# A change to a kernel

A Trainium2 kernel in Tile for eight cores. Each change is traced through the code before it is run; then its result is given, and at the end why.

## The inputs

From the reference program:

~~~python
D_MODEL = 2048
BATCH = 1
SEQ = 512
DEPTH = 1
MEM_LEN = 256
DA_HEADS = 4
DA_HEAD_DIM = 128
DA_V_DIM = 2 * DA_HEAD_DIM
RET_HEADS = 4
RET_QK_DIM = 128
RET_V_DIM = 256
MIX_WIDTH = DA_HEADS * DA_V_DIM + RET_HEADS * RET_V_DIM
COL_SIZES = (
    DA_HEADS * 2 * DA_HEAD_DIM,
    DA_HEADS * 2 * DA_HEAD_DIM,
    DA_HEADS * DA_V_DIM,
    RET_HEADS * RET_QK_DIM,
    RET_HEADS * RET_QK_DIM,
    RET_HEADS * RET_V_DIM,
    RET_HEADS * RET_V_DIM,
)
IN_COLS = sum(COL_SIZES)
XATTN_HEADS = 4
XATTN_HEAD_DIM = D_MODEL // XATTN_HEADS
D_FF = ((8 * D_MODEL + 3 * 256 - 1) // (3 * 256)) * 256
BLOCK = 128
CHUNK = 128
NORM_EPS = 1e-6
NEG_INF = -1e30
kernel_name = "hybrid_diffattn_retention_block"
_drawn_inputs = setup_float32
def setup_float32(seed: int = 0) -> dict:
    key = jax.random.key(0)
    ks = jax.random.split(key, 24)
    f32 = jnp.float32
    def w(k, shape, fan_in):
        return jax.random.normal(k, shape, f32) * fan_in ** -0.5
    def gain(k, shape):
        return 1.0 + 0.02 * jax.random.normal(k, shape, f32)
    return {
        "x": jax.random.normal(ks[0], (BATCH, SEQ, D_MODEL), f32),
        "mem": jax.random.normal(ks[1], (BATCH, MEM_LEN, D_MODEL), f32),
        "norm_mix_g": gain(ks[2], (DEPTH, D_MODEL)),
        "w_in": w(ks[3], (DEPTH, D_MODEL, IN_COLS), D_MODEL),
        "lambda_q1": 0.1 * jax.random.normal(ks[4], (DEPTH, DA_HEAD_DIM), f32),
        "lambda_k1": 0.1 * jax.random.normal(ks[5], (DEPTH, DA_HEAD_DIM), f32),
        "lambda_q2": 0.1 * jax.random.normal(ks[6], (DEPTH, DA_HEAD_DIM), f32),
        "lambda_k2": 0.1 * jax.random.normal(ks[7], (DEPTH, DA_HEAD_DIM), f32),
        "da_subln_g": gain(ks[8], (DEPTH, DA_V_DIM)),
        "w_o": w(ks[9], (DEPTH, MIX_WIDTH, D_MODEL), MIX_WIDTH),
        "norm_x_g": gain(ks[10], (DEPTH, D_MODEL)),
        "norm_mem_g": gain(ks[11], (DEPTH, D_MODEL)),
        "w_xq": w(ks[12], (DEPTH, D_MODEL, D_MODEL), D_MODEL),
        "w_xk": w(ks[13], (DEPTH, D_MODEL, D_MODEL), D_MODEL),
        "w_xv": w(ks[14], (DEPTH, D_MODEL, D_MODEL), D_MODEL),
        "w_xo": w(ks[15], (DEPTH, D_MODEL, D_MODEL), D_MODEL),
        "norm_ffn_g": gain(ks[16], (DEPTH, D_MODEL)),
        "w_gate": w(ks[17], (DEPTH, D_MODEL, D_FF), D_MODEL),
        "w_up": w(ks[18], (DEPTH, D_MODEL, D_FF), D_MODEL),
        "w_down": w(ks[19], (DEPTH, D_FF, D_MODEL), D_FF),
        "norm_f_g": gain(ks[20], (D_MODEL,)),
    }
def setup_float32(seed=0):
    import zlib
    import numpy as np
    out = dict(_drawn_inputs(seed))
    spreads = {}
    factors = {'lambda_q1': 6.996,
     'da_subln_g': 5.815,
     'norm_x_g': 8.0,
     'norm_mem_g': 8.0,
     'norm_ffn_g': 4.615,
     'norm_f_g': 2.872}
    for name, (base, spread) in spreads.items():
        noise = np.random.default_rng([zlib.crc32(name.encode()), seed]).standard_normal(out[name].shape)
        drawn = base * np.exp(spread * noise) if base else spread * noise
        out[name] = __import__('jax').numpy.asarray(drawn.astype(out[name].dtype))
    for name, factor in factors.items():
        out[name] = (out[name] * factor).astype(out[name].dtype)
    return out
def setup_inputs():
    return {k: jnp.asarray(v).astype(jnp.bfloat16) for k, v in setup_float32(0).items()}
~~~

## The kernel

This version passes the check below. Parts that the changes do not touch are left out, as marked.

~~~python
import math
import numpy as np
from concourse import mybir
import concourse.bass as bass
BF = mybir.dt.bfloat16
HF = mybir.dt.float16
F32 = mybir.dt.float32
I32 = mybir.dt.int32
ACT = mybir.ActivationFunctionType
ALU = mybir.AluOpType
AX = mybir.AxisListType
G8 = [list(range(8))]
C8 = ("core_a", "core_b", "hbm")
EPS = 1e-6
LAM_INIT = 0.8 - 0.6 * math.exp(-0.3 * 0)
def input_shard_spec():
    return {
        "w_o": (None, None, C8),
        "norm_x_g": (None, C8),
        "w_xq": (None, None, ("core_a", "core_b")),
        "w_xk": (None, None, ("core_a", "core_b")),
        "w_xv": (None, None, C8),
# ... lines 23 to 35 left out
    tab = np.zeros((8, 128, 1160), np.float32)
# ... lines 37 to 51 left out
def kernel(tc, ins, outs):
    nc = tc.nc
    V, S, P, T, Q = nc.vector, nc.scalar, nc.gpsimd, nc.tensor, nc.sync
# ... lines 55 to 57 left out
    pid = Q.partition_id()
    pid_a = S.partition_id()
    pid_t = T.partition_id()
    pid_v = V.partition_id()
    jt = (pid_t % 2) * 128
    jv = (pid_v % 2) * 128
    pairv = (pid_v // 2) * 2
    ET = mybir.EngineType
    with tc.sbuf_pool(name="sb", bufs=1) as sp, tc.sbuf_pool(name="wk", bufs=2) as wp, \
# ... lines 67 to 69 left out
        def big():
            return pp.tile([128, 512], F32, name="pb", tag="b")
        def fbank():
            return pf.tile([128, 512], F32, name="pfb", tag="f")
        def small(shape, dt):
            return pq.tile(shape, dt, name="pss", tag="s")
        def collective(srcs, dsts, pats, stream=None):
            with tc.collective(replica_groups=G8, shared_outs=[d for d in dsts], sems=1, stream=stream) as cc:
                (r,) = cc.sems
                tot = 0
                for s, d, pat in zip(srcs, dsts, pats):
                    tot += cc.remote_dma_broadcast_einops(d, s, remote_sem=r, repeat=pat)
                cc.wait_inc(r, tot, acquire=[d for d in dsts])
        xT = sp.tile([128, 16, 512], BF, name="xT", tag="C")
        xg = sp.tile([128, 16, 512], HF, name="xg", tag="U")
        W = sp.tile([128, 16, 768], BF, name="W", tag="A")
        xoT = sp.tile([128, 2, 512], BF, name="xoT")
        gm = sp.tile([128, 2, 16], BF, name="gm")
        wv = ins["w_in"][0].rearrange("(k p) c -> p k c", p=128)
        def load_w(eng, p, a, b):
            r, h = p // 4, p % 4
            for o, d, w in ((h * 256 + r * 5120, 0, 256), (1024 + h * 256 + r * (2560 - h * 128), 256, 128),
                            (1152 + h * 256 + r * (1920 - h * 128), 384, 128), (2048 + h * 256 + r * 2048, 512, 256)):
                eng.dma_start(out=W[:, a:b, d:d + w], in_=wv[:, a:b, bass.ds(o, w)])
        def load_x(a, b):
            Q.dma_start_transpose(out=xT[:, a:b, :], in_=x2d[:, a * 128:b * 128])
        lamr = sp.tile([1, 4, 128], BF, name="lamr")
        gsub = sp.tile([128, 2], BF, name="gsub")
        gxb = sp.tile([128, 4], BF, name="gxb")
        tab = sp.tile([128, 1024], F32, name="tab", tag="T2")
        biasT, decT = tab[:, 0:512], tab[:, 512:1024]
        idc = sp.tile([128, 136], F32, name="idc")
        idf, cst = idc[:, 0:128], idc[:, 128:136]
        load_x(0, 1)
        load_w(S, pid_a, 0, 1)
        Q.dma_start_transpose(out=gm[:, 0:1, :], in_=ins["norm_mix_g"][0].rearrange("(k p) -> k p", p=128))
        load_x(1, 2)
        load_w(S, pid_a, 1, 2)
        load_x(2, 4)
        load_w(Q, pid, 2, 4)
        load_x(4, 8)
        load_w(Q, pid, 4, 8)
        load_x(8, 16)
        load_w(Q, pid, 8, 12)
        load_w(Q, pid, 12, 16)
        for i, nm in enumerate(("lambda_q1", "lambda_k1", "lambda_q2", "lambda_k2")):
            P.dma_start(out=lamr[:, i, :], in_=ins[nm][0:1, :])
        P.dma_start(out=gsub[:], in_=ins["da_subln_g"][0].rearrange("(t p) -> p t", p=128))
        P.dma_start(out=gxb[:, 0:2], in_=ins["norm_x_g"][0].rearrange("(t p) -> p t", p=128))
        P.dma_start(out=gxb[:, 2:4], in_=ins["norm_ffn_g"][0].rearrange("(t p) -> p t", p=128))
        tabv = tab_d[bass.ds(pid * 128, 128), :]
        Q.dma_start(out=tab[:], in_=tabv[:, 0:1024])
        Q.dma_start(out=idc[:], in_=tabv[:, 1024:1160])
        memT = sp.tile([128, 16, 256], BF, name="memT", tag="G0")
        Q.dma_start_transpose(out=memT[:], in_=mem2d[:, :])
        Q.dma_start_transpose(out=gm[:, 1:2, :], in_=ins["norm_mem_g"][0].rearrange("(k p) -> k p", p=128))
        wvx = sp.tile([128, 16, 256], BF, name="wvx", tag="G1")
        Q.dma_start(out=wvx[:], in_=ins["w_xv"][0].rearrange("(k p) c -> p k c", p=128))
        wk = sp.tile([128, 16, 512], BF, name="wk", tag="D")
        wkv = ins["w_xk"][0].rearrange("(k p) c -> p k c", p=128)
        for a in (0, 8):
            Q.dma_start(out=wk[:, a:a + 8], in_=wkv[:, a:a + 8])
        WqT = sp.tile([128, 4, 2048], BF, name="WqT", tag="B")
        Q.dma_start_transpose(out=WqT[:], in_=ins["w_xq"][0])
        Q.dma_start_transpose(out=xoT[:], in_=x2d[:, bass.ds(pid * 256, 256)])
        wC = sp.tile([128, 2, 16, 256], BF, name="wC", tag="C")
        wo, wxo = wC[:, 0], wC[:, 1]
        paced = []
        def bulk(out, in_, depth=3):
            d = Q.dma_start(out=out, in_=in_)
            if len(paced) >= depth:
                tc.add_manual_dep(d.ins, paced[-depth].ins.name, mybir.DependencyInfo(
                    mybir.DependencyClass.Sync, mybir.DependencyReason.DATA), reason="prefetch depth")
            paced.append(d)
        for dst, nm in ((wo, "w_o"), (wxo, "w_xo")):
            src = ins[nm][0].rearrange("(k p) c -> p k c", p=128)
            for a in (0, 8):
                bulk(dst[:, a:a + 8], src[:, a:a + 8])
        ones = sp.tile([128, 128], F32, name="ones")
        V.memset(ones[:], 1.0)
        mean1 = sp.tile([128, 1], BF, name="mean1")
        V.memset(mean1[:], 1.0 / 2048.0)
        gmf = sp.tile([128, 2, 16], F32, name="gmf")
        V.tensor_copy(gmf[:, 0, :], gm[:, 0, :])
        def rsqrt(out, ms, w):
            m = wp.tile([128, 4], F32, name="nm", tag="nm")
            t = wp.tile([128, 4], F32, name="nt", tag="nt")
            m, t = m[:, 0:w], t[:, 0:w]
            V.tensor_scalar(m, ms, -0.5, -0.5 * EPS, ALU.mult, ALU.add)
            yield
            V.tensor_scalar(out.bitcast(I32), m.bitcast(I32), -0.5, 519526879.0, ALU.mult, ALU.add)
            yield
            for _ in range(2):
                if w == 1:
                    V.tensor_scalar(t, out, out, m, ALU.mult, ALU.mult)
                else:
                    V.tensor_tensor(t, out, out, ALU.mult)
                    yield
                    V.tensor_tensor(t, t, m, ALU.mult)
                yield
                V.scalar_tensor_tensor(out, t, 1.5, out, ALU.add, ALU.mult)
                yield
        def run(*gens):
            gens = list(gens)
            while gens:
                for g in list(gens):
                    try:
                        next(g)
                    except StopIteration:
                        gens.remove(g)
        def bcast(out, r, n, bank):
            dg = wp.tile([128, 4, 128], F32, name="dg", tag="bt", bufs=3)
            V.tensor_tensor(dg[:, 0:n], idf.unsqueeze(1).to_broadcast([128, n, 128]),
                            r.unsqueeze(2).to_broadcast([128, n, 128]), ALU.mult)
            for t in range(n):
                T.matmul(bank[:, t * 128:(t + 1) * 128], ones[:], dg[:, t], start=True, stop=True)
            S.copy(out, bank)
        pj = [big() for _ in range(4)] + [fbank() for _ in range(2)]
        acc = sp.tile([128, 2, 512], F32, name="acc", tag="T0")
        def square_group(src, width, a, n, col, first):
            sq = wp.tile([128, n, width], BF, name="sq", tag="rows", bufs=2)
# ... lines 191 to 207 left out
        def token_rms(ps, width, name):
            n = width // 128
            ms = sp.tile([128, n], F32, name="ms" + name)
            V.tensor_scalar(ms[:], ps[:], 1.0 / 2048.0, None, ALU.mult)
            r = sp.tile([128, n], F32, name="r" + name)
            run(rsqrt(r[:], ms[:], n))
            return r
        def scale_x(k):
            V.tensor_scalar(xg[:, k, :], xT[:, k, :], gmf[:, 0, k:k + 1], None, ALU.mult)
        def proj(k):
            for s in range(4):
                T.matmul(pj[s][:], W[:, k, s * 128:(s + 1) * 128], xg[:, k, :], start=(k == 0), stop=(k == 15))
            for t in range(4):
                T.matmul(pj[4 + t // 2][:, (t % 2) * 256:(t % 2) * 256 + 256], xg[:, k, t * 128:(t + 1) * 128],
                         W[:, k, 512:768], start=(k == 0 and t % 2 == 0), stop=(k == 15), skip_group_check=True)
        scale_x(0)
        proj(0)
        scale_x(1)
        proj(1)
        for k in (2, 3):
            scale_x(k)
        for k in (2, 3):
            proj(k)
        for k in range(4, 8):
            scale_x(k)
# ... lines 233 to 241 left out
        square_group(xT, 512, 12, 4, 0, False)
        proj(12)
        rx = token_rms(token_mean(512, 0), 512, "x")
        idh = sp.tile([128, 128], HF, name="idh")
        V.tensor_copy(idh[:], idf)
        gxf = sp.tile([128, 4], F32, name="gxf")
        V.tensor_copy(gxf[:], gxb[:])
        gda = sp.tile([128, 2], F32, name="gda")
        V.tensor_scalar(gda[:], gsub[:], cst[:, 3:4], None, ALU.mult)
        ltmp = sp.tile([1, 2, 128], F32, name="ltmp")
        ldot = sp.tile([1, 4], F32, name="ldot")
        for i in range(2):
            V.tensor_tensor_reduce(out=ltmp[:, i, :], in0=lamr[:, 2 * i, :], in1=lamr[:, 2 * i + 1, :],
                                   scale=1.0, scalar=0.0, op0=ALU.mult, op1=ALU.add, accum_out=ldot[:, i:i + 1])
        S.activation(ldot[:, 2:4], ldot[:, 0:2], ACT.Exp)
        lam1 = sp.tile([1, 1], F32, name="lam1")
        V.scalar_tensor_tensor(lam1[:], ldot[:, 2:3], LAM_INIT, ldot[:, 3:4], ALU.add, ALU.subtract)
        proj(13)
        lps = small([128, 1], F32)
        T.matmul(lps[:], ones[0:1, :], lam1[:], start=True, stop=True)
        coef = sp.tile([128, 2], F32, name="coef")
        V.tensor_copy(coef[:, 0:1], cst[:, 0:1])
        V.tensor_scalar(coef[:, 1:2], lps[:], cst[:, 4:5], None, ALU.mult)
        for k in range(14, 16):
            proj(k)
        rbx = sp.tile([128, 512], F32, name="rbx", tag="T5")
        bcast(rbx[:], rx, 4, small([128, 512], F32)[:])
        mg = memT[:].bitcast(HF)
        P.tensor_copy(gmf[:, 1, :], gm[:, 1, :])
        msq = [wp.tile([128, 8, 256], BF, name="msq%d" % g, tag="rows", bufs=2) for g in range(2)]
        for g in range(2):
            P.tensor_tensor(msq[g][:], memT[:, g * 8:g * 8 + 8, :], memT[:, g * 8:g * 8 + 8, :], ALU.mult)
            for k in range(g * 8, g * 8 + 8):
                P.tensor_scalar(mg[:, k, :], memT[:, k, :], gmf[:, 1, k:k + 1], None, ALU.mult)
        qk = sp.tile([128, 3, 512], HF, name="qk", tag="QK")
        q0, k0t, k1t = qk[:, 0], qk[:, 1], qk[:, 2]
        cv = sp.tile([128, 4, 512], HF, name="cv", tag="T3")
        c01 = cv[:, 0:2, :]
        vv = cv[:, 2:4, :].rearrange("p a (b f) -> p (a b) f", b=2)
        Fg = sp.tile([128, 2, 512], F32, name="Fg", tag="T1")
        def evacuate(hf):
            h = slice(hf * 256, hf * 256 + 256)
            V.scalar_tensor_tensor(k1t[:, h], pj[3][:, h], 128 ** -0.5, rbx[:, h], ALU.mult, ALU.mult)
            kr = wp.tile([128, 256], HF, name="kr", tag="on")
            S.activation(kr[:], k1t[:, h], ACT.Copy, scale=cst[:, 1:2])
            yield
            V.tensor_tensor(c01[:, 0, h], pj[0][:, h], rbx[:, h], ALU.mult)
            yield
            V.tensor_tensor(k0t[:, h], pj[2][:, h], rbx[:, h], ALU.mult)
            yield
            V.scalar_tensor_tensor(q0[:, h], c01[:, 0, h], cst[:, 2:3], kr[:], ALU.mult, ALU.add)
            yield
            V.tensor_tensor(c01[:, 1, h], pj[1][:, h], rbx[:, h], ALU.mult)
            yield
        def values(hf):
            for t in range(2 * hf, 2 * hf + 2):
                S.activation(vv[:, t, :], pj[4 + t // 2][:, (t % 2) * 256:(t % 2) * 256 + 256], ACT.Copy,
                             scale=rx[:, t:t + 1])
                yield
        ths = [None, None]
        def gate_tanh(hf):
            th = ths[hf] = wp.tile([128, 2, 256], HF, name="th", tag="th", bufs=1)
            S.activation(th[:], c01[:, :, hf * 256:hf * 256 + 256], ACT.Tanh, scale=0.5)
        def gate_mul(hf):
            h = slice(hf * 256, hf * 256 + 256)
            V.scalar_tensor_tensor(ths[hf][:], ths[hf][:], 1.0, c01[:, :, h], ALU.add, ALU.mult)
            for c in range(2):
                S.activation(Fg[:, c, h], ths[hf][:, c, :], ACT.Identity, scale=cst[:, 5:6], bias=gda[:, c:c + 1])
        xvT = sp.tile([128, 2, 256], BF, name="xvT")
        xvall = sp.tile([128, 8, 2, 256], BF, name="xvall", tag="G1")
        xkT = sp.tile([128, 4, 128], HF, name="xkT")
        M = sp.tile([128, 16, 128], HF, name="M", tag="M")
        N = sp.tile([128, 8, 256], BF, name="N", tag="N")
        rbm = sp.tile([128, 256], F32, name="rbm")
        def fill_rm():
            ps = small([128, 2], F32)
            for g in range(2):
                for k in range(8):
                    for t in range(2):
                        T.matmul(ps[:, t:t + 1], msq[g][:, k, t * 128:(t + 1) * 128], mean1[:],
                                 start=(g == 0 and k == 0 and t == 0), stop=(g == 1 and k == 7), skip_group_check=True)
                yield
            rm = sp.tile([128, 2], F32, name="rm")
            msm = sp.tile([128, 2], F32, name="msm")
            V.tensor_copy(msm[:], ps[:])
            run(rsqrt(rm[:], msm[:], 2))
            bcast(rbm[:], rm, 2, small([128, 256], F32)[:])
            yield
        def fill_xv():
            banks = [fbank(), fbank()]
            for c in range(2):
                for k in range(16):
                    T.matmul(banks[c][:, 0:256], wvx[:, k, c * 128:(c + 1) * 128], mg[:, k, :], start=(k == 0), stop=(k == 15))
                    if k % 4 == 3:
                        yield
            yield from fill_rm()
            for c in range(2):
                V.tensor_tensor(xvT[:, c, :], banks[c][:, 0:256], rbm[:], ALU.mult)
        def fill_xk():
            for c in range(4):
                ps = fbank()
                for k in range(16):
                    T.matmul(ps[:, 0:128], wk[:, k, c * 128:(c + 1) * 128], mg[:, k, bass.ds(jt, 128)],
                             start=(k == 0), stop=(k == 15))
                    if k % 8 == 7:
                        yield
                V.tensor_tensor(xkT[:, c, :], ps[:, 0:128], rbm[:, bass.ds(jv, 128)], ALU.mult)
        def fill_m():
            for g in range(4):
                ps = fbank()
                for d in range(4):
                    for c in range(4):
                        T.matmul(ps[:, d * 128:(d + 1) * 128], WqT[:, c, (g * 4 + d) * 128:(g * 4 + d + 1) * 128],
                                 xkT[:, c, :], start=(c == 0), stop=(c == 3))
                    if d % 2:
                        yield
                S.copy(M[:, g * 4:g * 4 + 4, :], ps[:].rearrange("p (d k) -> p d k", d=4))
        def fill_n():
            for h in range(4):
                for j in range(2):
                    ps = fbank()
                    for c in range(4):
                        T.matmul(ps[:, 0:256], xvall[:, 2 * h + c // 2, c % 2, j * 128:(j + 1) * 128],
                                 wxo[:, 4 * h + c, :], start=(c == 0), stop=(c == 3))
                    V.tensor_copy(N[:, 2 * h + j, :], ps[:, 0:256])
                    yield
        def chain(*gens):
            for g in gens:
                yield from g
        done = set()
        def mark(name):
            done.add(name)
            return
            yield
        fillers = chain(fill_xv(), mark("xv"), fill_xk(), fill_m(), mark("m"), fill_n(), mark("n"))
        def fill_to(name):
            while name not in done:
                next(fillers, None)
        def fill(n):
            for _ in range(n):
                next(fillers, None)
        mixed = [sp.tile([128, 2, 256], HF, name="mixed%d" % i) for i in range(2)]
        mixall = [sp.tile([128, 8, 2, 256], HF, name="mixall%d" % i, tag="G%d" % (2 + i)) for i in range(2)]
        hs = [dict() for _ in range(4)]
        def score(i):
            n = (i + 1) * 128
            qs = slice(i * 128, (i + 1) * 128)
            d = hs[i]
            if i < 2:
                b = small([128, 2, 256], F32)
                d["s"] = [b[:, 0, 0:n], b[:, 1, 0:n]]
            else:
                d["s"] = [big()[:, 0:n], big()[:, 0:n]]
            T.matmul(d["s"][0], q0[:, qs], k0t[:, 0:n], start=True, stop=True)
            T.matmul(d["s"][1], c01[:, 1, qs], k1t[:, 0:n], start=True, stop=True)
        def soft(i):
            n = (i + 1) * 128
            u0 = 384 - i * 128
            d = hs[i]
            st = d["st"] = wp.tile([128, 8], F32, name="st", tag="st")
            d["e"] = []
            for c in range(2):
                bt = wp.tile([128, 512], F32, name="bt", tag="bt", bufs=3)
                V.tensor_tensor_reduce(out=bt[:, 0:n], in0=d["s"][c], in1=biasT[:, u0:u0 + n], scale=-1.0,
                                       scalar=3.0e38, op0=ALU.add, op1=ALU.min, accum_out=st[:, c:c + 1])
                e = wp.tile([128, 512], HF, name="e%d" % c, tag="e%d" % c)
                S.activation(e[:, 0:n], bt[:, 0:n], ACT.Exp, bias=st[:, c:c + 1], scale=-1.0,
                             accum_out=st[:, 4 + c:5 + c])
                d["e"].append(e)
                yield
            td = d["td"] = wp.tile([128, 512], HF, name="td", tag="A")
            V.tensor_tensor(td[:, 0:n], d["s"][0], decT[:, u0:u0 + n], ALU.mult)
            yield
        def combine(i):
            d = hs[i]
            st = d["st"]
            V.reciprocal(st[:, 6:8], st[:, 4:6])
            yield
            V.tensor_tensor(st[:, 6:8], st[:, 6:8], coef[:], ALU.mult)
            yield
            dg = d["dg"] = wp.tile([128, 2, 128], HF, name="dgh", tag="dgh")
            for c in range(2):
                V.tensor_scalar(dg[:, c], idh[:], st[:, 6 + c:7 + c], None, ALU.mult)
                yield
        def flip(i):
            d = hs[i]
            pt = small([128, 4, 128], F32)
            for b in range(i + 1):
                bs = slice(b * 128, (b + 1) * 128)
                T.matmul(pt[:, b, :], d["td"][:, bs], idh[:], start=True, stop=False)
                for c in range(2):
                    T.matmul(pt[:, b, :], d["e"][c][:, bs], d["dg"][:, c], start=False, stop=(c == 1))
            AT = d["AT"] = wp.tile([128, 4, 128], HF, name="AT", tag="AT")
            S.copy(AT[:, 0:i + 1, :], pt[:, 0:i + 1, :])
        def weigh(i):
            d = hs[i]
            op = d["op"] = big()
            for b in range(i + 1):
                T.matmul(op[:, 0:256], d["AT"][:, b, :], vv[:, b, :], start=(b == 0), stop=(b == i))
            jk = wp.tile([128, 256], BF, name="jk", tag="jk", bufs=1)
            d["so"] = wp.tile([128, 2], F32, name="so", tag="so")
            S.activation(jk[:], op[:, 0:256], ACT.Square, scale=1.0 / 16.0, accum_out=d["so"][:, 0:1])
        def normal(i):
            so = hs[i]["so"]
            return rsqrt(so[:, 1:2], so[:, 0:1], 1)
        def finish_on(i):
            d = hs[i]
            on = d["on"] = wp.tile([128, 256], HF, name="on", tag="on")
            S.activation(on[:], d["op"][:, 0:256], ACT.Copy, scale=d["so"][:, 1:2])
        def finish_mix(i):
            on = hs[i]["on"]
            pm = small([128, 2, 128], HF)
            for c in range(2):
                T.transpose(pm[:, c, :], on[:, c * 128:(c + 1) * 128], idh[:])
            V.tensor_tensor(mixed[i // 2][:, :, (i % 2) * 128:(i % 2) * 128 + 128], pm[:],
                            Fg[:, :, i * 128:(i + 1) * 128], ALU.mult)
        def heads_out(hf):
            collective([mixed[hf][:]], [mixall[hf][:]], ["R p c f -> S p R c f"], stream=hf)
        run(evacuate(0), values(0))
        score(0)
        score(1)
        run(soft(0))
        gate_tanh(0)
        run(soft(1), combine(0))
        flip(0)
        run(evacuate(1))
        score(2)
        run(combine(1))
        weigh(0)
        flip(1)
        run(values(1))
        run(soft(2), normal(0))
        finish_on(0)
        weigh(1)
        score(3)
        run(combine(2))
        gate_mul(0)
        fill(1)
        finish_mix(0)
        run(soft(3), normal(1))
        flip(2)
        finish_on(1)
        gate_tanh(1)
        weigh(2)
        fill(1)
        run(combine(3), normal(2))
        finish_mix(1)
        heads_out(0)
        flip(3)
        gate_mul(1)
        finish_on(2)
        fill(1)
        weigh(3)
        finish_mix(2)
        fill(1)
        run(normal(3))
        finish_on(3)
        fill(2)
        finish_mix(3)
        heads_out(1)
        fill(8)
        fill_to("xv")
        collective([xvT[:]], [xvall[:]], ["R p c f -> S p R c f"])
        wgt = sp.tile([128, 16, 704], BF, name="wgt", tag="A")
        wup = sp.tile([128, 16, 704], BF, name="wup", tag="U")
        wgu = [wgt, wup]
        for a in range(0, 16, 2):
            for i, nm in enumerate(("w_gate", "w_up")):
                bulk(wgu[i][:, a:a + 2, :], ins[nm][0].rearrange("(k p) c -> p k c", p=128)[:, a:a + 2, :])
        gfb = sp.tile([128, 256], BF, name="gfb")
        Q.dma_start(out=gfb[:], in_=ins["norm_f_g"][:].partition_broadcast(128))
        x1 = sp.tile([128, 2, 512], F32, name="x1", tag="T0")
        x2 = sp.tile([128, 2, 512], F32, name="x2", tag="T1")
        x2b = sp.tile([128, 2, 512], BF, name="x2b", tag="T5")
        def hilo(pl, o, ms, n):
            V.tensor_copy(pl[:, o:o + n], ms)
            V.tensor_tensor(pl[:, o + n:o + 2 * n], ms, pl[:, o:o + n], ALU.subtract)
        def residual(hf, banks, res, xt, gcol, name, dt):
            ts = slice(hf * 256, hf * 256 + 256)
            pl = wp.tile([128, 516], dt, name="pl" + name, tag="pl")
            sq = wp.tile([128, 2, 256], BF, name="sq" + name, tag="rows", bufs=2)
# ... lines 523 to 527 left out
            for t in range(2):
                for c in range(2):
                    T.matmul(ps[:, t:t + 1], sq[:, c, t * 128:(t + 1) * 128], mean1[:], start=(c == 0), stop=(c == 1))
            hilo(pl, 512, ps[:], 2)
            return pl
        def half_stats(every, name):
            ms = wp.tile([128, 2], F32, name="hss" + name, tag="hss")
            V.tensor_reduce(ms[:], every[:, :, 512:516].rearrange("p r (h t) -> p t r h", h=2), AX.XY, ALU.add)
            r = sp.tile([128, 2], F32, name="hr" + name)
            run(rsqrt(r[:], ms[:], 2))
            return r
        x1all = [sp.tile([128, 8, 516], HF, name="x1all%d" % i, tag=("D" if i == 0 else "G0")) for i in range(2)]
        PTall = [sp.tile([128, 8, 256], HF, name="PTall%d" % i, tag="T%d" % (2 + i)) for i in range(2)]
        x2all = [sp.tile([128, 8, 516], BF, name="x2all%d" % i, tag=("G2" if i == 0 else "G0")) for i in range(2)]
        def out_proj(hf):
            banks = [big(), big()]
            for c in range(2):
                for k in range(16):
                    T.matmul(banks[c][:, 0:256], wo[:, k, c * 128:(c + 1) * 128], mixall[hf][:, k // 2, k % 2, :],
                             start=(k == 0), stop=(k == 15))
            pl = residual(hf, [b[:, 0:256] for b in banks], xoT, x1, 0, "a", HF)
            collective([pl[:]], [x1all[hf][:]], ["R p f -> S p R f"], stream=hf)
        cs = [dict() for _ in range(2)]
        def cross_scores(hf):
            d = cs[hf]
            ps = big()[:, 0:256].rearrange("p (t k) -> p t k", t=2)
            for t in range(2):
                for k in range(16):
                    T.matmul(ps[:, t, :], x1all[hf][:, k // 2, (k % 2) * 256 + t * 128:(k % 2) * 256 + t * 128 + 128],
                             M[:, k, :], start=(k == 0), stop=(k == 15))
            r1 = half_stats(x1all[hf], "a%d" % hf)
            rs = sp.tile([128, 2, 2], F32, name="rs%d" % hf)
            V.tensor_scalar(rs[:, 0, :], r1[:], 512 ** -0.5, None, ALU.mult)
            V.tensor_scalar(rs[:, 1, :], r1[:], -(512 ** -0.5), None, ALU.mult)
            sm = d["sm"] = sp.tile([128, 2, 2], F32, name="sm%d" % hf)
            nm = sp.tile([128, 2], F32, name="nm%d" % hf)
            V.tensor_reduce(nm[:], ps, AX.X, ALU.max)
            V.tensor_tensor(sm[:, 0, :], nm[:], rs[:, 1, :], ALU.mult)
            E = d["E"] = wp.tile([128, 2, 128], F32, name="E%d" % hf, tag="f1k", bufs=4)
            for t in range(2):
                S.activation(E[:, t, :], ps[:, t, :], ACT.Exp, bias=sm[:, 0, t:t + 1], scale=rs[:, 0, t:t + 1],
                             accum_out=sm[:, 1, t:t + 1])
            d["all"] = sp.tile([128, 8, 4], F32, name="small_all%d" % hf)
            collective([sm[:].rearrange("p a t -> p (a t)")], [d["all"][:]], ["R p f -> S p R f"], stream=hf)
        def cross_merge(hf):
            d = cs[hf]
            pr = sp.tile([128, 2, 4], F32, name="pr%d" % hf)
            V.tensor_copy(pr[:], d["all"][:, bass.ds(pairv, 2), :])
            mn = sp.tile([128, 2], F32, name="mn%d" % hf)
            V.tensor_tensor(mn[:], pr[:, 0, 0:2], pr[:, 1, 0:2], ALU.min)
            dm = sp.tile([128, 3, 2], F32, name="dm%d" % hf)
            for j in range(2):
                V.tensor_tensor(dm[:, j, :], mn[:], pr[:, j, 0:2], ALU.subtract)
            V.tensor_tensor(dm[:, 2, :], mn[:], d["sm"][:, 0, :], ALU.subtract)
            em = sp.tile([128, 3, 2], F32, name="em%d" % hf)
            S.activation(em[:], dm[:], ACT.Exp)
            V.tensor_tensor(em[:, 0:2, :], em[:, 0:2, :], pr[:, :, 2:4], ALU.mult)
            V.tensor_tensor(em[:, 0, :], em[:, 0, :], em[:, 1, :], ALU.add)
            V.reciprocal(em[:, 0, :], em[:, 0, :])
            V.tensor_tensor(em[:, 2, :], em[:, 2, :], em[:, 0, :], ALU.mult)
            Pn = sp.tile([128, 2, 128], HF, name="Pn%d" % hf)
            pt = small([128, 2, 128], HF)
            for t in range(2):
                V.tensor_scalar(Pn[:, t, :], d["E"][:, t, :], em[:, 2, t:t + 1], None, ALU.mult)
                T.transpose(pt[:, t, :], Pn[:, t, :], idh[:])
            PT = sp.tile([128, 2, 128], HF, name="PT%d" % hf)
            V.tensor_copy(PT[:], pt[:])
            collective([PT[:].rearrange("p t f -> p (t f)")], [PTall[hf][:]], ["R p f -> S p R f"], stream=hf)
        def cross_out(hf):
            ts = slice(hf * 256, hf * 256 + 256)
            banks = [big(), big()]
            for c in range(2):
                for k in range(8):
                    T.matmul(banks[c][:, 0:256], N[:, k, c * 128:(c + 1) * 128], PTall[hf][:, k, :],
                             start=(k == 0), stop=(k == 7))
            pl = residual(hf, [b[:, 0:256] for b in banks], x1, x2, 2, "b", BF)
            collective([pl[:]], [x2all[hf][:]], ["R p f -> S p R f"], stream=hf)
            V.tensor_copy(x2b[:, :, ts], x2[:, :, ts])
        out_proj(0)
        fill(2)
        out_proj(1)
        fill_to("m")
        cross_scores(0)
        fill(4)
        cross_merge(0)
        cross_scores(1)
        fill(4)
        cross_merge(1)
        fill_to("n")
        cross_out(0)
        cross_out(1)
        wdA = sp.tile([128, 32, 256], BF, name="wdA", tag="B")
        wdB = sp.tile([128, 12, 256], BF, name="wdB", tag="G1")
        def wd(k):
            return wdA[:, k, :] if k < 32 else wdB[:, k - 32, :]
        wdv = ins["w_down"][0].rearrange("(r q) c -> r q c", q=704)
        for r in range(8):
            src = wdv[r, 0:640, :].rearrange("(t p) c -> p t c", p=128)
            if r < 6:
                bulk(out=wdA[:, r * 5:r * 5 + 5, :], in_=src)
            elif r == 6:
                bulk(out=wdA[:, 30:32, :], in_=src[:, 0:2, :])
                bulk(out=wdB[:, 0:3, :], in_=src[:, 2:5, :])
            else:
                bulk(out=wdB[:, 3:8, :], in_=src)
        for r in range(8):
            bulk(out=wdB[(r % 2) * 64:(r % 2) * 64 + 64, 8 + r // 2, :], in_=wdv[r, 640:704, :])
        haD = sp.tile([128, 2, 8, 2, 256], BF, name="haD", tag="D")
        hC = sp.tile([128, 8192], BF, name="hC", tag="C")
        hG = sp.tile([128, 8, 2, 256], BF, name="hG", tag="G2")
# ... lines 638 to 640 left out
        hst = [sp.tile([64, 8, 256], BF, name="hst%d" % i, tag="G3") for i in range(2)]
        hpkt = sp.tile([128, 2, 4, 256], BF, name="hpkt", tag="N")
        rb2t = sp.tile([128, 2, 256], F32, name="rb2t", tag="QK")
        hpk = [hpkt[:, 0], hpkt[:, 1]]
        wgx = sp.tile([128, 16, 128], BF, name="wgx", tag="M")
        for i in range(2):
            P.tensor_copy(wgx[:, :, i * 64:(i + 1) * 64], wgu[i][:, :, 640:704])
        hid = [[wp.tile([128, 2, 256], BF, name="hid0", tag="hid", bufs=3), wp.tile([128, 2, 256], BF, name="hid1", tag="hid", bufs=3),
                wp.tile([128, 1, 256], BF, name="hidc", tag="hidc")] for _ in range(2)]
        hid2 = [wp.tile([64, 256], BF, name="hid2", tag="hid2") for _ in range(2)]
        def row_norm(hf):
            bcast(rb2t[:, hf], half_stats(x2all[hf], "b%d" % hf), 2, small([128, 256], F32)[:])
        def xk(hf, k):
            return x2all[hf][:, k // 2, (k % 2) * 256:(k % 2) * 256 + 256]
        def swiglu(pg, pu, rg, ru, n, dst):
            gs = wp.tile([n, 256], F32, name="gs", tag="f1k", bufs=4)
            us = wp.tile([n, 256], F32, name="us", tag="f1k", bufs=4)
            sg = wp.tile([n, 256], F32, name="sg", tag="f1k", bufs=4)
            V.tensor_tensor(gs[:], pg, rg, ALU.mult)
            S.activation(sg[:], gs[:], ACT.Tanh, scale=0.5)
            V.scalar_tensor_tensor(us[:], pu, 0.5, ru, ALU.mult, ALU.mult)
            V.scalar_tensor_tensor(sg[:], sg[:], 1.0, gs[:], ALU.add, ALU.mult)
            V.tensor_tensor(dst, sg[:], us[:], ALU.mult)
        def hidden(hf, t):
            banks = [big(), big()]
            for i in range(2):
                for k in range(16):
                    T.matmul(banks[i][:, 0:256], wgu[i][:, k, t * 128:(t + 1) * 128], xk(hf, k), start=(k == 0), stop=(k == 15))
            if hf == 0 and t == 0:
                row_norm(0)
            if hf == 0 and t == 3:
                row_norm(1)
            rb2 = rb2t[:, hf]
            swiglu(banks[0][:, 0:256], banks[1][:, 0:256], rb2, rb2, 128, hid[hf][t // 2][:, t % 2, :])
            if t == 1 or t == 3:
                collective([hid[hf][t // 2][:]], [hall[hf][t // 2]], ["R p c f -> S p R c f"])
        def hidden_last(hf):
            ph = big()
            for k in range(16):
                T.matmul(ph[:, 0:256], wgx[:, k, :], xk(hf, k), start=(k == 0), stop=(k == 15))
            rb2 = rb2t[:, hf]
            swiglu(ph[0:64, 0:256], ph[64:128, 0:256], rb2[0:64, :], rb2[64:128, :], 64, hid2[hf][:])
            collective([hid[hf][2][:], hid2[hf][:]], [hall[hf][2], hst[hf][:]], ["R p c f -> S p R c f", "R p f -> S p R f"])
        def repack(hf):
            for e in range(2):
                S.copy(hpk[hf][e * 64:(e + 1) * 64],
                       hst[hf][:].rearrange("p (i e) f -> p i e f", e=2)[:, :, e, :])
        for hf in range(2):
            for t in range(5):
                hidden(hf, t)
                if hf == 1 and t == 1:
                    repack(0)
            hidden_last(hf)
        x3 = [None] * 4
        def down(tt):
            hf, t = tt // 2, tt % 2
# ... lines 697 to 707 left out
            pl = wp.tile([128, 258], BF, name="plf", tag="plf")
            jk = wp.tile([128, 256], BF, name="jkf", tag="jk", bufs=1)
            fs = wp.tile([128, 1], F32, name="fs", tag="fs")
# ... lines 711 to 713 left out
            x3[tt] = wp.tile([128, 8, 258], BF, name="x3", tag="rows", bufs=2)
            collective([pl[:]], [x3[tt][:]], ["R p f -> S p R f"], stream=t)
        def store(tt):
            ss = wp.tile([128, 2], F32, name="fss", tag="fss")
            V.tensor_reduce(ss[:, 0:1], x3[tt][:, :, 256:258], AX.XY, ALU.add)
            run(rsqrt(ss[:, 1:2], ss[:, 0:1], 1))
            ot = sp.tile([128, 8, 256], BF, name="ot", tag="T0")
# ... lines 721 to 734 left out
~~~

## The check

Each version is built for the chip and then run in the instruction-level simulator with its race detector on. The run must end, and the outputs must be finite and agree with the reference within bounds. A version can fail by a data race, a semaphore race, a deadlock, NaN or inf, wrong values, a read of memory that it has not written, or a refusal by the build. The simulator fills memory that was never written with NaN and refuses most reads of bytes that still belong to an earlier tile. Tile gives a tile its slot at its first write; tiles of one tag take their slots in the order in which the code first writes them, while other ready work may be reordered; a deadlock over slots is found when the kernel is built.

## Change 1, to the kernel above

~~~diff
--- before.py
+++ after.py
@@ -96,7 +96,8 @@
         lamr = sp.tile([1, 4, 128], BF, name="lamr")
         gsub = sp.tile([128, 2], BF, name="gsub")
         gxb = sp.tile([128, 4], BF, name="gxb")
-        tab = sp.tile([128, 1024], F32, name="tab", tag="T2")
+        tcv = sp.tile([128, 2064], F32, name="tcv", tag="T2")
+        tab = tcv[:, 0:1024]
         biasT, decT = tab[:, 0:512], tab[:, 512:1024]
         idc = sp.tile([128, 136], F32, name="idc")
         idf, cst = idc[:, 0:128], idc[:, 128:136]
@@ -106,7 +107,7 @@
         load_x(1, 2)
         load_w(S, pid_a, 1, 2)
         load_x(2, 4)
-        load_w(Q, pid, 2, 4)
+        load_w(S, pid_a, 2, 4)
         load_x(4, 8)
         load_w(Q, pid, 4, 8)
         load_x(8, 16)
@@ -118,13 +119,11 @@
         P.dma_start(out=gxb[:, 0:2], in_=ins["norm_x_g"][0].rearrange("(t p) -> p t", p=128))
         P.dma_start(out=gxb[:, 2:4], in_=ins["norm_ffn_g"][0].rearrange("(t p) -> p t", p=128))
         tabv = tab_d[bass.ds(pid * 128, 128), :]
-        Q.dma_start(out=tab[:], in_=tabv[:, 0:1024])
+        Q.dma_start(out=tab, in_=tabv[:, 0:1024])
         Q.dma_start(out=idc[:], in_=tabv[:, 1024:1160])
         memT = sp.tile([128, 16, 256], BF, name="memT", tag="G0")
         Q.dma_start_transpose(out=memT[:], in_=mem2d[:, :])
         Q.dma_start_transpose(out=gm[:, 1:2, :], in_=ins["norm_mem_g"][0].rearrange("(k p) -> k p", p=128))
-        wvx = sp.tile([128, 16, 256], BF, name="wvx", tag="G1")
-        Q.dma_start(out=wvx[:], in_=ins["w_xv"][0].rearrange("(k p) c -> p k c", p=128))
         wk = sp.tile([128, 16, 512], BF, name="wk", tag="D")
         wkv = ins["w_xk"][0].rearrange("(k p) c -> p k c", p=128)
         for a in (0, 8):
@@ -134,6 +133,7 @@
         Q.dma_start_transpose(out=xoT[:], in_=x2d[:, bass.ds(pid * 256, 256)])
         wC = sp.tile([128, 2, 16, 256], BF, name="wC", tag="C")
         wo, wxo = wC[:, 0], wC[:, 1]
+        wvx = sp.tile([128, 16, 256], BF, name="wvx", tag="G1")
         paced = []
         def bulk(out, in_, depth=3):
             d = Q.dma_start(out=out, in_=in_)
@@ -141,7 +141,7 @@
                 tc.add_manual_dep(d.ins, paced[-depth].ins.name, mybir.DependencyInfo(
                     mybir.DependencyClass.Sync, mybir.DependencyReason.DATA), reason="prefetch depth")
             paced.append(d)
-        for dst, nm in ((wo, "w_o"), (wxo, "w_xo")):
+        for dst, nm in ((wo, "w_o"), (wvx, "w_xv"), (wxo, "w_xo")):
             src = ins[nm][0].rearrange("(k p) c -> p k c", p=128)
             for a in (0, 8):
                 bulk(dst[:, a:a + 8], src[:, a:a + 8])
@@ -220,6 +220,14 @@
             for t in range(4):
                 T.matmul(pj[4 + t // 2][:, (t % 2) * 256:(t % 2) * 256 + 256], xg[:, k, t * 128:(t + 1) * 128],
                          W[:, k, 512:768], start=(k == 0 and t % 2 == 0), stop=(k == 15), skip_group_check=True)
+        ltmp = sp.tile([1, 2, 128], F32, name="ltmp")
+        ldot = sp.tile([1, 4], F32, name="ldot")
+        for i in range(2):
+            V.tensor_tensor_reduce(out=ltmp[:, i, :], in0=lamr[:, 2 * i, :], in1=lamr[:, 2 * i + 1, :],
+                                   scale=1.0, scalar=0.0, op0=ALU.mult, op1=ALU.add, accum_out=ldot[:, i:i + 1])
+        S.activation(ldot[:, 2:4], ldot[:, 0:2], ACT.Exp)
+        lam1 = sp.tile([1, 1], F32, name="lam1")
+        V.scalar_tensor_tensor(lam1[:], ldot[:, 2:3], LAM_INIT, ldot[:, 3:4], ALU.add, ALU.subtract)
         scale_x(0)
         proj(0)
         scale_x(1)
@@ -248,34 +256,32 @@
         V.tensor_copy(gxf[:], gxb[:])
         gda = sp.tile([128, 2], F32, name="gda")
         V.tensor_scalar(gda[:], gsub[:], cst[:, 3:4], None, ALU.mult)
-        ltmp = sp.tile([1, 2, 128], F32, name="ltmp")
-        ldot = sp.tile([1, 4], F32, name="ldot")
-        for i in range(2):
-            V.tensor_tensor_reduce(out=ltmp[:, i, :], in0=lamr[:, 2 * i, :], in1=lamr[:, 2 * i + 1, :],
-                                   scale=1.0, scalar=0.0, op0=ALU.mult, op1=ALU.add, accum_out=ldot[:, i:i + 1])
-        S.activation(ldot[:, 2:4], ldot[:, 0:2], ACT.Exp)
-        lam1 = sp.tile([1, 1], F32, name="lam1")
-        V.scalar_tensor_tensor(lam1[:], ldot[:, 2:3], LAM_INIT, ldot[:, 3:4], ALU.add, ALU.subtract)
-        proj(13)
-        lps = small([128, 1], F32)
-        T.matmul(lps[:], ones[0:1, :], lam1[:], start=True, stop=True)
-        coef = sp.tile([128, 2], F32, name="coef")
-        V.tensor_copy(coef[:, 0:1], cst[:, 0:1])
-        V.tensor_scalar(coef[:, 1:2], lps[:], cst[:, 4:5], None, ALU.mult)
-        for k in range(14, 16):
+        mg = memT[:].bitcast(HF)
+        msq = [wp.tile([128, 8, 256], BF, name="msq%d" % g, tag="rows", bufs=2) for g in range(2)]
+        V.tensor_copy(gmf[:, 1, :], gm[:, 1, :])
+        for g in range(2):
+            S.activation(msq[g][:], memT[:, g * 8:g * 8 + 8, :], ACT.Square)
+            for k in range(g * 8, g * 8 + 8):
+                V.tensor_scalar(mg[:, k, :], memT[:, k, :], gmf[:, 1, k:k + 1], None, ALU.mult)
+        for k in range(13, 16):
             proj(k)
         rbx = sp.tile([128, 512], F32, name="rbx", tag="T5")
         bcast(rbx[:], rx, 4, small([128, 512], F32)[:])
-        mg = memT[:].bitcast(HF)
-        P.tensor_copy(gmf[:, 1, :], gm[:, 1, :])
-        msq = [wp.tile([128, 8, 256], BF, name="msq%d" % g, tag="rows", bufs=2) for g in range(2)]
+        lps = small([128, 3], F32)
+        T.matmul(lps[:, 0:1], ones[0:1, :], lam1[:], start=True, stop=True)
         for g in range(2):
-            P.tensor_tensor(msq[g][:], memT[:, g * 8:g * 8 + 8, :], memT[:, g * 8:g * 8 + 8, :], ALU.mult)
-            for k in range(g * 8, g * 8 + 8):
-                P.tensor_scalar(mg[:, k, :], memT[:, k, :], gmf[:, 1, k:k + 1], None, ALU.mult)
+            for k in range(8):
+                for t in range(2):
+                    T.matmul(lps[:, 1 + t:2 + t], msq[g][:, k, t * 128:(t + 1) * 128], mean1[:],
+                             start=(g == 0 and k == 0 and t == 0), stop=(g == 1 and k == 7), skip_group_check=True)
+        coef = sp.tile([128, 2], F32, name="coef")
+        V.tensor_copy(coef[:, 0:1], cst[:, 0:1])
+        V.tensor_scalar(coef[:, 1:2], lps[:, 0:1], cst[:, 4:5], None, ALU.mult)
+        msm = sp.tile([128, 2], F32, name="msm")
+        V.tensor_copy(msm[:], lps[:, 1:3])
         qk = sp.tile([128, 3, 512], HF, name="qk", tag="QK")
         q0, k0t, k1t = qk[:, 0], qk[:, 1], qk[:, 2]
-        cv = sp.tile([128, 4, 512], HF, name="cv", tag="T3")
+        cv = tcv[:, 1024:2048].bitcast(HF).rearrange("p (a f) -> p a f", a=4)
         c01 = cv[:, 0:2, :]
         vv = cv[:, 2:4, :].rearrange("p a (b f) -> p (a b) f", b=2)
         Fg = sp.tile([128, 2, 512], F32, name="Fg", tag="T1")
@@ -313,18 +319,9 @@
         M = sp.tile([128, 16, 128], HF, name="M", tag="M")
         N = sp.tile([128, 8, 256], BF, name="N", tag="N")
         rbm = sp.tile([128, 256], F32, name="rbm")
-        def fill_rm():
-            ps = small([128, 2], F32)
-            for g in range(2):
-                for k in range(8):
-                    for t in range(2):
-                        T.matmul(ps[:, t:t + 1], msq[g][:, k, t * 128:(t + 1) * 128], mean1[:],
-                                 start=(g == 0 and k == 0 and t == 0), stop=(g == 1 and k == 7), skip_group_check=True)
-                yield
+        def mem_rms():
             rm = sp.tile([128, 2], F32, name="rm")
-            msm = sp.tile([128, 2], F32, name="msm")
-            V.tensor_copy(msm[:], ps[:])
-            run(rsqrt(rm[:], msm[:], 2))
+            yield from rsqrt(rm[:], msm[:], 2)
             bcast(rbm[:], rm, 2, small([128, 256], F32)[:])
             yield
         def fill_xv():
@@ -334,18 +331,17 @@
                     T.matmul(banks[c][:, 0:256], wvx[:, k, c * 128:(c + 1) * 128], mg[:, k, :], start=(k == 0), stop=(k == 15))
                     if k % 4 == 3:
                         yield
-            yield from fill_rm()
             for c in range(2):
                 V.tensor_tensor(xvT[:, c, :], banks[c][:, 0:256], rbm[:], ALU.mult)
         def fill_xk():
+            ps = fbank()[:].rearrange("p (c k) -> p c k", c=4)
             for c in range(4):
-                ps = fbank()
                 for k in range(16):
-                    T.matmul(ps[:, 0:128], wk[:, k, c * 128:(c + 1) * 128], mg[:, k, bass.ds(jt, 128)],
+                    T.matmul(ps[:, c, :], wk[:, k, c * 128:(c + 1) * 128], mg[:, k, bass.ds(jt, 128)],
                              start=(k == 0), stop=(k == 15))
                     if k % 8 == 7:
                         yield
-                V.tensor_tensor(xkT[:, c, :], ps[:, 0:128], rbm[:, bass.ds(jv, 128)], ALU.mult)
+            V.tensor_tensor(xkT[:], ps, rbm[:, bass.ds(jv, 128)].unsqueeze(1).to_broadcast([128, 4, 128]), ALU.mult)
         def fill_m():
             for g in range(4):
                 ps = fbank()
@@ -371,9 +367,8 @@
         done = set()
         def mark(name):
             done.add(name)
-            return
-            yield
-        fillers = chain(fill_xv(), mark("xv"), fill_xk(), fill_m(), mark("m"), fill_n(), mark("n"))
+            yield
+        fillers = chain(fill_xk(), mark("xk"), fill_m(), mark("m"), fill_xv(), mark("xv"), fill_n(), mark("n"))
         def fill_to(name):
             while name not in done:
                 next(fillers, None)
@@ -460,48 +455,48 @@
         run(evacuate(0), values(0))
         score(0)
         score(1)
+        run(evacuate(1), mem_rms())
+        gate_tanh(0)
         run(soft(0))
-        gate_tanh(0)
+        score(2)
         run(soft(1), combine(0))
         flip(0)
-        run(evacuate(1))
-        score(2)
-        run(combine(1))
+        fill(1)
         weigh(0)
+        gate_mul(0)
+        run(soft(2), combine(1))
         flip(1)
         run(values(1))
-        run(soft(2), normal(0))
-        finish_on(0)
+        fill(1)
         weigh(1)
         score(3)
-        run(combine(2))
-        gate_mul(0)
+        run(normal(0), combine(2))
+        finish_on(0)
+        fill(1)
+        flip(2)
+        run(soft(3), normal(1))
         fill(1)
         finish_mix(0)
-        run(soft(3), normal(1))
-        flip(2)
         finish_on(1)
+        weigh(2)
         gate_tanh(1)
-        weigh(2)
         fill(1)
-        run(combine(3), normal(2))
         finish_mix(1)
         heads_out(0)
+        gate_mul(1)
+        run(normal(2), combine(3))
+        fill(1)
         flip(3)
-        gate_mul(1)
         finish_on(2)
         fill(1)
         weigh(3)
         finish_mix(2)
+        run(normal(3))
+        fill(2)
+        finish_on(3)
         fill(1)
-        run(normal(3))
-        finish_on(3)
-        fill(2)
         finish_mix(3)
         heads_out(1)
-        fill(8)
-        fill_to("xv")
-        collective([xvT[:]], [xvall[:]], ["R p c f -> S p R c f"])
         wgt = sp.tile([128, 16, 704], BF, name="wgt", tag="A")
         wup = sp.tile([128, 16, 704], BF, name="wup", tag="U")
         wgu = [wgt, wup]
@@ -536,8 +531,9 @@
             r = sp.tile([128, 2], F32, name="hr" + name)
             run(rsqrt(r[:], ms[:], 2))
             return r
-        x1all = [sp.tile([128, 8, 516], HF, name="x1all%d" % i, tag=("D" if i == 0 else "G0")) for i in range(2)]
-        PTall = [sp.tile([128, 8, 256], HF, name="PTall%d" % i, tag="T%d" % (2 + i)) for i in range(2)]
+        x1all = [sp.tile([128, 8, 516], HF, name="x1all%d" % i, tag=("T2" if i == 0 else "G0")) for i in range(2)]
+        PTt = sp.tile([128, 2, 8, 256], HF, name="PTt", tag="D")
+        PTall = [PTt[:, i] for i in range(2)]
         x2all = [sp.tile([128, 8, 516], BF, name="x2all%d" % i, tag=("G2" if i == 0 else "G0")) for i in range(2)]
         def out_proj(hf):
             banks = [big(), big()]
@@ -603,15 +599,18 @@
             pl = residual(hf, [b[:, 0:256] for b in banks], x1, x2, 2, "b", BF)
             collective([pl[:]], [x2all[hf][:]], ["R p f -> S p R f"], stream=hf)
             V.tensor_copy(x2b[:, :, ts], x2[:, :, ts])
+        fill_to("xk")
+        fill(4)
         out_proj(0)
-        fill(2)
+        fill_to("m")
         out_proj(1)
-        fill_to("m")
+        fill_to("xv")
+        collective([xvT[:]], [xvall[:]], ["R p c f -> S p R c f"])
         cross_scores(0)
-        fill(4)
+        cross_scores(1)
+        fill(3)
         cross_merge(0)
-        cross_scores(1)
-        fill(4)
+        fill(3)
         cross_merge(1)
         fill_to("n")
         cross_out(0)
@@ -620,18 +619,6 @@
         wdB = sp.tile([128, 12, 256], BF, name="wdB", tag="G1")
         def wd(k):
             return wdA[:, k, :] if k < 32 else wdB[:, k - 32, :]
-        wdv = ins["w_down"][0].rearrange("(r q) c -> r q c", q=704)
-        for r in range(8):
-            src = wdv[r, 0:640, :].rearrange("(t p) c -> p t c", p=128)
-            if r < 6:
-                bulk(out=wdA[:, r * 5:r * 5 + 5, :], in_=src)
-            elif r == 6:
-                bulk(out=wdA[:, 30:32, :], in_=src[:, 0:2, :])
-                bulk(out=wdB[:, 0:3, :], in_=src[:, 2:5, :])
-            else:
-                bulk(out=wdB[:, 3:8, :], in_=src)
-        for r in range(8):
-            bulk(out=wdB[(r % 2) * 64:(r % 2) * 64 + 64, 8 + r // 2, :], in_=wdv[r, 640:704, :])
         haD = sp.tile([128, 2, 8, 2, 256], BF, name="haD", tag="D")
         hC = sp.tile([128, 8192], BF, name="hC", tag="C")
         hG = sp.tile([128, 8, 2, 256], BF, name="hG", tag="G2")
@@ -648,6 +635,22 @@
         hid = [[wp.tile([128, 2, 256], BF, name="hid0", tag="hid", bufs=3), wp.tile([128, 2, 256], BF, name="hid1", tag="hid", bufs=3),
                 wp.tile([128, 1, 256], BF, name="hidc", tag="hidc")] for _ in range(2)]
         hid2 = [wp.tile([64, 256], BF, name="hid2", tag="hid2") for _ in range(2)]
+        def load_down(after):
+            paced.append(after)
+            paced.append(after)
+            paced.append(after)
+            wdv = ins["w_down"][0].rearrange("(r q) c -> r q c", q=704)
+            for r in range(8):
+                src = wdv[r, 0:640, :].rearrange("(t p) c -> p t c", p=128)
+                if r < 6:
+                    bulk(out=wdA[:, r * 5:r * 5 + 5, :], in_=src)
+                elif r == 6:
+                    bulk(out=wdA[:, 30:32, :], in_=src[:, 0:2, :])
+                    bulk(out=wdB[:, 0:3, :], in_=src[:, 2:5, :])
+                else:
+                    bulk(out=wdB[:, 3:8, :], in_=src)
+            for r in range(8):
+                bulk(out=wdB[(r % 2) * 64:(r % 2) * 64 + 64, 8 + r // 2, :], in_=wdv[r, 640:704, :])
         def row_norm(hf):
             bcast(rb2t[:, hf], half_stats(x2all[hf], "b%d" % hf), 2, small([128, 256], F32)[:])
         def xk(hf, k):
@@ -661,11 +664,12 @@
             V.scalar_tensor_tensor(us[:], pu, 0.5, ru, ALU.mult, ALU.mult)
             V.scalar_tensor_tensor(sg[:], sg[:], 1.0, gs[:], ALU.add, ALU.mult)
             V.tensor_tensor(dst, sg[:], us[:], ALU.mult)
+        last_mm = [None]
         def hidden(hf, t):
             banks = [big(), big()]
             for i in range(2):
                 for k in range(16):
-                    T.matmul(banks[i][:, 0:256], wgu[i][:, k, t * 128:(t + 1) * 128], xk(hf, k), start=(k == 0), stop=(k == 15))
+                    last_mm[0] = T.matmul(banks[i][:, 0:256], wgu[i][:, k, t * 128:(t + 1) * 128], xk(hf, k), start=(k == 0), stop=(k == 15))
             if hf == 0 and t == 0:
                 row_norm(0)
             if hf == 0 and t == 3:
@@ -688,6 +692,8 @@
         for hf in range(2):
             for t in range(5):
                 hidden(hf, t)
+                if hf == 0 and t == 0:
+                    load_down(last_mm[0])
                 if hf == 1 and t == 1:
                     repack(0)
             hidden_last(hf)
~~~

### Trace

**Step 1, the hunks.**
- `tcv` [128, 2064] F32, tag T2, replaces `tab`; `tab` becomes its columns 0:1024, and its load uses the AP.
- `load_w` for k 2..3 moves from Q to S.
- `wvx` (tag G1) is loaded through `bulk`, between `w_o` and `w_xo`.
- The lambda block moves before `scale_x(0)`.
- `msq`/`mg`: P becomes S (Square) and V, moved before `proj(13)`.
- `lps` becomes [128, 3] and also holds the mem sums; `msm` is filled there.
- `cv` becomes a bitcast of `tcv[:, 1024:2048]`; T3 disappears.
- `fill_rm` becomes `mem_rms`; `fill_xk` uses one bank; `mark` yields; fillers run xk, m, xv, n.
- The attention schedule is reordered.
- `x1all[0]` goes to T2; the `PTall` pair becomes `PTt` in D.
- The tail is reordered; `load_down` is called after `hidden(0, 0)`.

**Step 2, `cv` shape and bytes.** Columns 1024:2048 F32 are bytes 4096:8192. Viewed as HF that is 2048 elements, and `"p (a f) -> p a f", a=4` gives f=512, as before. `vv` merges a (stride 512) and b (stride 256), which is regular. The view changes element width, while the printed `memT[:].bitcast(HF)` does not; the Trainium skill does not say how the builder treats that. A natural view scales the last dim, and no printed line contradicts it. `tab` ends at byte 4096, so the DMA and `cv` are disjoint. Columns 2048:2064 are never read. `evacuate` writes `c01` and `values` writes `vv` before `score` and `weigh` read them.

**Step 3, space.** T2+T3 were 4096+4096; T2 is now 8256, a growth of 64 bytes. Tagged `sp` maxima: A 24576, B, C and D 49152, U 22528, G0 to G3 8256+8192+8256+8192, T0 and T1 8192, T2 8256, T5 2048, QK 3072, M 4096, N 4096: 158912. Untagged `sp`, about 13940. `wp`: bt 6144, rows 8256, e0, e1 and A 6144, f1k 4096, hid 3072, pl 2064, AT 2048, seven tags near 1 KiB (dgh, on, th, hidc, hid2, plf, and jk at 512), plus crumbs: about 38670. Total about 211520 against roughly 212992 by the Trainium skill's SBUF page (about 208 KiB usable). Alignment and left-out tiles can eat part of the 1470 bytes, but the earlier version fitted with 64 fewer. Tight, and no line shows it passing the limit.

**Step 4, `lps`.** Does a later start destroy a column? Matmul 1 writes column 0 with start and stop. At g=0, k=0, t=0 start clears the bank's bits, not column 0's data; column 1 is written. At t=1 there is no start, column 2's bit is clear, so it overwrites. A middle trip (g=0, k=5) adds to both; the last is g=1, k=7. The Trainium skill's PSUM page gives exactly this rule. V reads `lps[:, 0:1]` and `lps[:, 1:3]` after all of them in code, and Tile orders same-bank accesses of two engines. `lam1`, `ones` and `mean1` are all written earlier.

**Step 5, `mg` in place.** S reads `memT[:, 0:8]` for `msq[0]`; V then overwrites k=0..7; S reads 8:16, untouched; V overwrites those. These are accesses of the same tile, so the WAR edges exist. Each V op reads and writes identical 2-byte addresses, so there is no shift between input and output. `gmf[:, 1, :]` is copied first, from `gm` loaded on Q. "rows" has two slots: `msq[0]` and `msq[1]` take them after the x squares, and both are released by the `lps` matmuls. The body of `square_group` is partly left out.

**Step 6, lambda move.** `lamr` is loaded by P earlier in code; the V reduces wait for it. `ldot[:, 2:4]` is written by S before `lam1` reads it.

**Step 7, `mem_rms` and slots.** Tag s order: rbx bank, `lps`, score 0, score 1, rbm bank. With two s slots (the pool line is left out; four b and two f banks are held by `pj`), the rbm bank needs score 0 released, which needs V in `soft(0)`. That takes two bt tiles. bt order: rbx `dg`, rbm `dg`, bt, bt; with three slots the second bt needs rbx's `dg`, finished earlier. Does `soft(0)` need `rbm`? No: it uses `biasT`, `decT` and the scores. Then `soft(1)` may need rbm's `dg` slot, which is free once `soft(0)` has let the bank go. There is no cycle. `flip(0)`'s bank follows the rbm bank.

**Step 8, `fill_xk`.** One bank of 4×128 F32 is 2 KiB. Group c=1's start clears bits only, and c=0 is already complete; `fill_m` uses the same sequential form. The final `tensor_tensor` has one PSUM input and one SBUF broadcast of `rbm`, legal for V. The first fill is before `values(1)`: it needs an f slot, and `pj[4]` is released by `values(0)`. `rbm` is written by `mem_rms`, run before any fill.

**Step 9, filler counts.** Ten fills precede `wgt`: eight in xk, the ninth does `xkT` and the mark, the tenth starts m. `fill_to("xk")` is idle, `fill(4)` leaves m at five of eight, `fill_to("m")` finishes it after `out_proj(0)`. `M` is written before `cross_scores(0)`. `fill_to("xv")` completes `xvT` before its collective, and `fill_n` starts after that collective.

**Step 10, G0.** `out_proj(1)` writes `x1all[1]` (G0) in code before `fill_xv` reads `mg` in that slot. Can it lock? The collective waits for `memT`'s release, which needs `fill_xv`'s 32 matmuls. Those need `wvx`, `mg` and two f banks freed by `S.copy(M...)`; none needs `x1all[1]`. T can take them while the collective is held, and `cross_scores(1)`, the reader, comes later. No cycle, and no overlap, since the slot is granted only on release.

**Step 11, other tags.** T2: the last `tcv` reads (`soft(3)`, `gate_mul(1)`, `weigh(3)`) precede `out_proj(0)`. D: `wk` ends with xk, `PTt` is first written in `cross_merge(0)`, `haD` follows `cross_out(1)`. The two `PTt` halves are disjoint for the two streams. G1: wvx, xvall, `wdB` in that order. G2 and `x2all` are unchanged.

**Step 12, attention order.** st, e0/e1 and dgh have two slots: `soft(2)` reuses slots freed by `combine(0)` and `flip(0)`; `soft(3)` those of `combine(1)` and `flip(1)`. AT 2 follows `weigh(0)`, AT 3 `weigh(1)`. "on": on2 follows `finish_mix(0)`. "th" has one slot, and `gate_mul(0)` precedes `gate_tanh(1)`. b: score 3 reuses score 2's banks after `soft(2)`. `Fg` half 0 precedes `finish_mix(0)`, half 1 precedes `finish_mix(2)`.

**Step 13, `load_down`.** Three copies of `after` make `paced[-3]` that matmul for the first three loads; the fourth waits on the first load. The matmul depends on `wgu`, loaded by earlier DMAs, so no loop forms. `wd` is read only in `down` (partly left out), after the calls. `.ins` on a matmul result is the same attribute used for the DMA. The S-queue `load_w` and the paced `wvx` keep their readers behind tracked writes.

**Step 14, weighing.** No fault was followed to a failure. Remaining exposure is the width-changing bitcast, 64 bytes of space and the slot waits. The riskiest new access is `x1all[1]` over `memT` with `fill_xv` still to come; it is closed by `fill_xv` needing only `wvx`, `mg` and f banks. The forecast is a pass.

Verdict before the run: it passes the check (chance of passing: 82 in 100).

### Result

The version passed the check.

## Why change 1 passed

A near version read memory that it had not written, or went out of bounds:

~~~text
concourse.bass_interp.WorkerFailure: Worker process crashed during simulation: 1 (exit code 1), 2 (exit code 1), 3 (exit code 1), 4 (exit code 1), 5 (exit code 1), 6 (exit code 1), 7 (exit code 1), 8 (exit code 1)
Worker 1 raised RuntimeError: Attempt to read data for sbuf tensor xvall_464 (id: 48) accessed memory that's potentially conflicting with
- wvx_178 (line 136, id: 20)
(The other workers' errors are in this exception's `raised`, and on stderr.)
~~~

From that version to this one:

~~~diff
--- before.py
+++ after.py
@@ -368,5 +368,4 @@
         def mark(name):
             done.add(name)
-            return
             yield
         fillers = chain(fill_xk(), mark("xk"), fill_m(), mark("m"), fill_xv(), mark("xv"), fill_n(), mark("n"))
~~~

The easiest place to break is the hand-over from `fill_xv` to `fill_n`. Both are in `chain(...)`, and `xvall` gets its data only from the collective issued after `fill_to("xv")`. `mark` now ends in a live `yield`. The `next` that finishes `xvT` stops there, `fill_to` sees "xv" in `done`, and the collective is issued. `fill_n` first runs at the later `fill(3)`.

The near version kept `return` before `yield`, so `mark` did not pause. That same `next` ran on to `fill_n`'s first yield: four matmuls with h=0, j=0 reading `xvall`, placed in code before the collective that writes it. `xvall` shares tag G1 with `wvx`, whose bytes were still there. The message names exactly that pair.

The deciding rule comes from the check's description: a tile gets its slot at its first write, and most reads of bytes that still belong to an earlier tile are refused. `cc.wait_inc` makes this core's later reads and writes of its `acquire=` buffers wait; these matmuls come earlier in the code, so it could not help.

The earlier kernel had the same `return`, but there "xv" was followed by `fill_xk`, which does not read `xvall`. The overrun past "m" into `fill_n` came after the collective. Moving `fill_xv` next to `fill_n` made the pause necessary.

On a chip. No chip run of this version is shown, and a pass in the simulator leaves that open.

The trace in hindsight. Step 9 decided it: "`fill_n` starts after that collective" is true, but the step does not name the `yield` in `mark` that makes it so; step 1 only lists "`mark` yields". Its counts hold: ten fills, eight yields in xk, m at five of eight. Step 14 calls `x1all[1]` over `memT` the riskiest access; the near run shows the hand-over at `mark` broke more easily.

The pass settles three doubts for the build and the simulator: the width-changing bitcast of `tcv`, the SBUF total, and `x1all[1]` written in code before `fill_xv` reads `mg`. Step 7's two s slots are inferred, since the pool line is left out. Step 3's total is partly estimated, and step 5 and step 13 lean on partly unseen `square_group` and `down`.

To carry over. When a change reorders generators in a chain driven by a done-marker, check that the marker yields, so the next generator cannot read a buffer before the code that writes it is issued.
